# A change to a kernel

A Trainium2 kernel in raw Bass. Each change is traced through the code before it is run; then its result is given, and at the end why.

## The inputs

From the reference program:

~~~python
D_MODEL = 2048
BATCH = 1
SEQ = 256
DEPTH = 2
DEC_BATCH = 8
DEC_SEQ = 8
PAST_LEN = 2048
PAGE_SIZE = 128
N_META = 16
N_EVEN = (DEPTH + 1) // 2
N_ODD = DEPTH // 2
D_A = D_MODEL // 2
H_A = 8
BS_A = D_A // H_A
CONV_A = 4
C_RG = 8.0
D_B = D_MODEL // 2
H_B = 8
DK_B = D_B // H_B
DV_B = D_B // H_B
CHUNK_B = 64
LB_FLOOR = 1e-30
D_C = D_MODEL // 2
GROUP_C = 16
G_C = D_C // GROUP_C
P_C = 64
D_FF = ((8 * D_MODEL // 3 + 127) // 128) * 128
CONV_F = 3
EPS = 1e-6
EVEN_SPLITS = (D_A, D_A, D_B, D_B, D_B, D_B)
EVEN_SPLIT_IDX = tuple(int(v) for v in np.cumsum(EVEN_SPLITS)[:-1])
kernel_name = "hybrid_rglru_hgrn2_s5_convffn_step"
F32 = jnp.float32
~~~

The reference program's inputs, by name, type and shape:

~~~text
x_prompt: float32 [1, 256, 2048]
x_sample: float32 [8, 8, 2048]
state_a_conv: float32 [1, 8, 3, 1024]
state_a_h: float32 [1, 8, 1024]
state_b_S: float32 [1, 8, 8, 128, 128]
state_c_re: float32 [1, 8, 64, 64]
state_c_im: float32 [1, 8, 64, 64]
state_ffn_conv: float32 [2, 8, 2, 5504]
meta_tokens: float32 [16, 2048]
g_mix: float32 [2, 2048]
w_in_e: float32 [1, 2048, 6144]
conv_a_w: float32 [1, 4, 1024]
conv_a_b: float32 [1, 1024]
w_ra: float32 [1, 8, 128, 128]
b_ra: float32 [1, 8, 128]
w_ia: float32 [1, 8, 128, 128]
b_ia: float32 [1, 8, 128]
lam_a: float32 [1, 1024]
lb_logits: float32 [1, 1024]
gn_b: float32 [1, 1024]
w_out_e: float32 [1, 2048, 2048]
w_in_c: float32 [1, 2048, 1024]
lam_re: float32 [1, 64, 64]
lam_im: float32 [1, 64, 64]
log_dt: float32 [1, 64]
bmat_re: float32 [1, 64, 64, 16]
bmat_im: float32 [1, 64, 64, 16]
cmat_re: float32 [1, 64, 16, 64]
cmat_im: float32 [1, 64, 16, 64]
d_skip: float32 [1, 1024]
w_glu_v: float32 [1, 1024, 2048]
w_glu_g: float32 [1, 1024, 2048]
g_ffn: float32 [2, 2048]
w_up: float32 [2, 2048, 5504]
w_gate: float32 [2, 2048, 5504]
conv_f_w: float32 [2, 3, 5504]
conv_f_b: float32 [2, 5504]
w_down: float32 [2, 5504, 2048]
g_final: float32 [2048]
~~~

## The kernel

This version passes the check below. Parts that the changes do not touch are left out, as marked.

~~~python
import numpy as np
import concourse.bass as bass
from concourse import mybir
from contextlib import ExitStack
F32 = mybir.dt.float32
F32R = mybir.dt.float32r
U32 = mybir.dt.uint32
ALU = mybir.AluOpType
ACT = mybir.ActivationFunctionType
ds = bass.ds
P = 128
D = 2048
# ... lines 13 to 16 left out
T = TP + NS * LS
# ... lines 18 to 62 left out
        self.eng, self.sem, self.base, self.k, self.i, self.per = eng, sem, 0, 0, None, 0
# ... lines 64 to 113 left out
    for q in range(-(-total // P)):
        a, b = q * P, min(total, (q + 1) * P)
        if a < own:
            out.append((q, 0, min(b, own) - a, "p", a))
        if b > own:
            lo = max(a, own)
            out.append((q, lo - a, b - lo, "s", lo - own))
    return out
STORES_A = len(conv_row_parts(216, 24)) + 2
STORES_F = len(conv_row_parts(774, 86))
STORES_C = 4
def build(nc, a, o):
    PH, _ = plan()
    ctx = ExitStack()
    with ctx:
        def sb(name, shape, dt=F32):
            return ctx.enter_context(nc.sbuf_tensor(name, shape, dt))
        def sem(name):
            return ctx.enter_context(nc.semaphore(name))
        X = sb("X", [P, DC, T])
        raw = sb("raw", [P, RING, TW])
        wh = sb("wh", [P, RING, TW], F32R)
# ... lines 136 to 142 stand in the diff
        sq = sb("sq", [P, T])
        hlast = sb("hlast", [P, 1 + NS, HEADS])
        ncva = sb("ncva", [P, 1 + NS, 3, HEADS])
        tiny = sb("tiny", [P, 12, HEADS])
        rate, lbm, oml = tiny[:, 0, :], tiny[:, 1, :], tiny[:, 2, :]
        arena = nc.sbuf_base
        arena += -arena % 32
        def place(name, shape, at, dt=F32):
            t = nc.alloc_sbuf_tensor_at(name, shape, dt, offset=arena + at)
            size = 4 * int(np.prod(shape[1:]))
            assert arena + at + size <= nc.sbuf_usable_end, (name, arena + at + size - nc.sbuf_usable_end)
            return t, at + size + (-size % 32)
        act, at_h = place("act", [P, 16, 2, T], 0, F32R)
        h, at_u = place("h", [P, DC, 2, T], at_h, F32R)
        def union(at, *items):
            out = []
            for name, shape in items:
                t, at = place(name, shape, at)
# ... lines 161 to 173 stand in the diff
        ENDS = (AV[:, 0, 2 * P:2 * P + CH], AV[:, 1, P:P + CH])
        QS_PAST = (QS[:, 0:160].rearrange("p (q x) -> p q x", x=40)[:, :, 0:LS], QS[:, 152:248].rearrange("p (q x) -> p q x", x=24)[:, :, 0:LS])
        sqj, tsq, tss, DG = union(0, ("sqj", [P, 3, 4, D // 4]), ("tsq", [P, 3, 4]), ("tss", [P, 4]), ("DG", [P, 3, P]))
        XC, RT = union(14 * slot_bytes, ("XC", [P, T]), ("RT", [P, T]))
        UPW = 2 + TP + NS * (2 + LS)
        UP, CV, GT, AC, SF, NCF, srow, orow = union(
            at_u, ("UP", [P, UPW]), ("CV", [P, UPW]), ("GT", [P, T]), ("AC", [P, T]),
            ("SF", [P, NS * 2, FFC]), ("NCF", [P, 1 + NS, 2, FFC]), ("srow", [P, 6, P]), ("orow", [P, 7, P]))
        BT, BX, st5 = union(0, ("BT", [P, 8, STEP, 2, P]), ("BX", [P, 2, 8, P]), ("st5", [P, NS, 2, PAIRS]))
        cq, = union(14 * slot_bytes, ("cq", [P, PAIRS, C5]))
        cp, = union(at_u + 11424, ("cp", [P, PAIRS, C5]))
        m0, m1 = union(0, ("m0", [P, 2, 2 * QUARTER * BLK]), ("m1", [P, 2, 2 * QUARTER * BLK]))
        SCt, g0, g1 = union(8 * slot_bytes, ("SCt", [P, 2, PAIRS, PCH]), ("g0", [P, 2, 3, 4, PAIRS]), ("g1", [P, 2, 3, 4, PAIRS]))
        ys5, = union(8 * slot_bytes + 4352, ("ys5", [P, YS_RING, T]))
        CT3 = BX.rearrange("p r j n -> p (r j) n").rearrange("p (j r) n -> p j r n", r=2)
        xs, CT4, SC, fin5 = union(at_h, ("xs", [P, 2, PAIRS, XW]), ("CT4", [P, 8, 2, P]), ("SC", [P, PCH, 2, PAIRS]),
                                  ("fin5", [P, 1 + NS, 2, PAIRS]))
        io5o, = union(4 * 16 * P * STEP, ("io5o", [2 * PAIRS, 9, P]))
        U5, K5 = union(at_u, ("U5", [P, 8, STEP * XW]), ("K5", [P, STEP, 8, 2 * C5]))
        sp5, = union(at_u, ("sp5", [P, SPREAD_RING, 2, QUARTER, 4, CH]))
        sq5, = union(at_u + 4 * 8 * STEP * XW, ("sq5", [P, 2, QUARTER, 3, CH]))
        bp, bq = union(at_u + 4 * 8 * STEP * XW, ("bp", [P, PAIRS, C5]), ("bq", [P, PAIRS, C5]))
        A64 = ncva.rearrange("p s r c -> p (s r c)")[:, 0:3 * PAIRS].rearrange("p (k q) -> p k q", k=3)
        at_f = at_u + 18080
        CT1, CT2, C0, B2, AP5, eye5 = union(
            at_f, ("CT1", [P, 8, 2, P]), ("CT2", [P, 8, 2, P]), ("C0", [P, 2, PAIRS, C5]), ("B2", [P, 2, PAIRS, C5]),
            ("AP5", [P, 3, len(POWERS), PAIRS]), ("eye5", [P, C5]))
        C4, = union(at_f + 4 * (16 * P * 2 + 2 * PAIRS * C5), ("C4", [P, 2, PAIRS, C5]))
        skip5, = union(at_u + 4 * (8 * STEP * XW + STEP * 8 * 2 * C5), ("skip5", [P, 8, C5]))
        tw5, = union(at_u + 11424, ("tw5", [P, 2, PAIRS]))
        r5, CN, io5, Bn = union(at_f, ("r5", [PAIRS, 16, P]), ("CN", [P, 2, 8, P5]), ("io5", [2 * PAIRS, NS, P]),
                                ("Bn", [P, 2, PAIRS, C5]))
        CX, = union(at_f, ("CX", [P, 2, 8, P]))
        CTs5 = (CT1, CT2, CT3, CT4)
        GS, VT = union(at_u, ("GS", [P, T]), ("VT", [P, T]))
        yo, = union(at_h, ("yo", [P, 3, D]))
        yg, sql, rs3 = union(at_u, ("yg", [P, 2, T]), ("sql", [P, T]), ("rs3", [P, 3]))
# ... lines 211 to 214 left out
        BO = bank[7]
# ... lines 216 to 222 left out
        evac = sem("evac")
        h_hi, h_lo = sem("h_hi"), sem("h_lo")
        act_hi, act_lo = sem("act_hi"), sem("act_lo")
        ssq_added = sem("ssq_added")
        ms_done = sem("ms_done")
        ms_inv = sem("ms_inv")
        rstd = sem("rstd")
        dchain, pchain = sem("dchain"), sem("pchain")
        consts_in, gains_in, rows_in = sem("consts_in"), sem("gains_in"), sem("rows_in")
        x_in = [sem(f"x_in{g}") for g in range(4)]
        rows_t, rows_c = sem("rows_t"), sem("rows_c")
        x_t, tok_sq, diag_made = sem("x_t"), sem("tok_sq"), sem("diag_made")
        once = sem("once")
        lam_v, lam_a = sem("lam_v"), sem("lam_a")
        out_dma = sem("out_dma")
        sg, sk, gated = sem("sg"), sem("sk"), sem("gated")
        lv_ready, lv_done, lv_taken = sem("lv_ready"), sem("lv_done"), sem("lv_taken")
        ks_end, tvm, masks_made, qs_zero = sem("ks_end"), sem("tvm"), sem("masks_made"), sem("qs_zero")
        conv_in, ct, xc, gates, gates_read = sem("conv_in"), sem("ct"), sem("xc"), sem("gates"), sem("gates_read")
        aa, th, t_in, mu, b_ready, ga, oa = sem("aa"), sem("th"), sem("t_in"), sem("mu"), sem("b_ready"), sem("ga"), sem("oa")
        kt, tk_copied = sem("kt"), sem("tk_copied")
# ... lines 244 to 249 stand in the diff
        sf_in, sf_t, sf_c = sem("sf_in"), sem("sf_t"), sem("sf_c")
        nc_t, nc_c, nc_v = sem("nc_t"), sem("nc_c"), sem("nc_v")
        in5, a5v, a5a, t5, x5, x5a, x5v, st_in = (sem(n) for n in ("in5", "a5v", "a5a", "t5", "x5", "x5a", "x5v", "st_in"))
        a_made, b2_made, cx_made, c0_made, ap_made, ct_made = (sem(n) for n in ("a_made", "b2_made", "cx_made", "c0_made", "ap_made", "ct_made"))
        ct4_zero, ct4_made, c4_made, skip_made = sem("ct4_zero"), sem("ct4_made"), sem("c4_made"), sem("skip_made")
        u5_zero, bx_made, bx_used, bt_t, bt_c, k_spread, k_made = (
            sem(n) for n in ("u5_zero", "bx_made", "bx_used", "bt_t", "bt_c", "k_spread", "k_made"))
        scan5, kconv, quarters, fourth, carried, ends5, spread5, fin_made, fs_t, fs_c, y_made, y5g = (
            sem(n) for n in ("scan5", "kconv", "quarters", "fourth", "carried", "ends5", "spread5", "fin_made", "fs_t", "fs_c", "y_made", "y5g"))
        gsig = sem("gsig")
        yg_done, y_t, y_c = sem("yg_done"), sem("y_t"), sem("y_c")
        sql_made, sums, mean_inv, root, by_dve, by_act = (
            sem(n) for n in ("sql_made", "sums", "mean_inv", "root", "by_dve", "by_act"))
        block = ctx.enter_context(nc.Block())
        flat = lambda x: x.rearrange("(c p) -> c p", p=P)
        rowsets = [
            [(a["g_mix"].rearrange("l (c p) -> (l c) p", p=P), 32), (a["g_ffn"].rearrange("l (c p) -> (l c) p", p=P), 32),
             (flat(a["g_final"]), 16)],
            *[[(a["conv_f_w"].rearrange("l k (c p) -> (l k c) p", p=P)[86 * q:86 * q + 86], 86)] for q in range(3)],
            [(a["conv_f_b"].rearrange("l (c p) -> (l c) p", p=P), 86)],
            [(a["conv_a_w"][0].rearrange("k (c p) -> (k c) p", p=P), 32), (flat(a["conv_a_b"][0]), 8),
# ... lines 271 to 293 left out
        def decays(h):
            if h == 1:
                return FM[:, 0:T]
            at, n = DECAYS[h]
            return FT[:, at:at + n]
# ... lines 299 to 303 left out
        XAs, CTs = padded(XA, 3 + TP, 3 + LS), padded(CT, 3 + TP, 3 + LS)
# ... lines 305 to 391 left out
        def _(e):
            sc = nc.scalar
            def round_tile(ph, i, j):
                e.wait_ge(landed[j % RING], (ph.slot_use(i, j) + 1) * 16)
                e.wait_ge(used, ph.tile(i, j) + 1 + RING)
                sc.activation(wh[:, j % RING, :], raw[:, j % RING, :], ACT.Copy).then_inc(rounded, 1)
            def hi_of_x(ph, i, r, g, c):
                e.wait_ge(evac, ph.group(i, r) + 1 + BANK_CREDIT)
                sc.activation(part(h, c, 0), one(X, c), ACT.Copy, scale=prm[:, ds(c + g, 1)]).then_inc(h_hi, 1)
# ... lines 401 to 408 left out
            def row_columns(q):
# ... lines 410 to 412 left out
                sc.activation(prm[:, c0:c0 + w], RB[q % 4][:, 0:w], ACT.Copy).then_inc(rows_c, 1)
            def round_first(j):
                e.wait_ge(landed[j], 16)
                sc.activation(wh[:, j, :], raw[:, j, :], ACT.Copy).then_inc(rounded, 1)
            row_columns(0)
            e.wait_ge(rows_c, 1)
            for g in range(4):
                for c in range(4 * g, 4 * g + 4):
                    e.wait_ge(x_t, c + 1)
                    sc.activation(h[:, c, 0, :], XB[c % 6][:, 0:T], ACT.Copy, scale=col("g_mix", c)).then_inc(h_hi, 1)
# ... lines 423 to 425 left out
                for t, n in enumerate((P, P, T - 2 * P)):
                    ins = sc.activation(sqj[0:n, t, g, :], xin[0:n, t, g * (D // 4):(g + 1) * (D // 4)], ACT.Square,
# ... lines 428 to 440 left out
            def head(i, ended):
                n = i + 1
                for j in range(12):
# ... lines 444 to 448 left out
                    if j == 1:
                        e.wait_ge(evac, ph.group(i, 0) + 1 + BANK_CREDIT)
                        sc.activation(FM[:], FZ[:], ACT.Sigmoid).then_inc(sg, 1)
                        sc.activation(K[:, 0:T], FZ[:], ACT.Sigmoid, scale=-1.0).then_inc(sk, 1)
                    if j == 7:
                        e.wait_ge(conv_in, n)
                        sc.activation(CT[:, 0:360], XA[:, 3:363], ACT.Identity, scale=dcol("conv_a_w", i, 24),
                                      bias=dcol("conv_a_b", i)).then_inc(ct, 1)
                    if j == 8:
# ... lines 458 to 460 left out
                        for r in range(2):
                            c0 = TP + r * 4 * LS
                            ins = sc.activation(QS_PAST[r], QF[:, c0:c0 + 4 * LS].rearrange("p (q w) -> p q w", q=4), ACT.Copy)
                        ins.then_inc(past_q, 1)
                        e.wait_ge(vt, n)
                        sc.activation(TV[:, 0:2, :], BO[:, 0:256].rearrange("p (a n) -> p a n", a=2), ACT.Copy)
                        sc.activation(TV[0:80, 2, :], BO[0:80, 256:384], ACT.Copy).then_inc(tv_copied, 1)
                    if j == 9:
                        e.wait_ge(evac, ph.group(i, 4) + 1 + BANK_CREDIT)
                        sc.activation(SB[:], GB[:], ACT.Sigmoid).then_inc(sbg, 1)
                    if j == 10:
                        e.wait_ge(gates, n)
                        sc.activation(RT[:], BM[0][:, 0:T], ACT.Sigmoid, bias=dcol("b_ra", i))
                        sc.activation(IG[:], BM[1][:, 0:T], ACT.Sigmoid, bias=dcol("b_ia", i)).then_inc(gates_read, 1)
                        e.wait_ge(gates_read, n)
                        sc.activation(AA[:], RT[:], ACT.Exp, scale=tiny[:, 0, ds(i, 1)]).then_inc(aa, 1)
                        sc.activation(CT[:, 0:T], RT[:], ACT.Tanh, scale=tiny[:, 0, ds(i, 1)]).then_inc(th, 1)
                    if j == 11:
                        e.wait_ge(t_in, n)
                        sc.activation(RT[:], RT[:], ACT.Sqrt, scale=-1.0).then_inc(mu, 1)
                        e.wait_ge(past_read, n)
                        sc.activation(OT[:], BO[:, 0:P], ACT.Copy).then_inc(past_copied_out, 1)
            def keys_taken(i):
                e.wait_ge(kt, i + 1)
                sc.activation(TK[:, 0:2, :], BM[0][:, 0:256].rearrange("p (a n) -> p a n", a=2), ACT.Copy)
                sc.activation(TK[0:80, 2, :], BM[0][0:80, 256:384], ACT.Copy).then_inc(tk_copied, 1)
            def gate_made(i):
                e.wait_ge(evac, ph_head.group(i, 5) + 1 + BANK_CREDIT)
                sc.activation(GA[:], GA[:], ACT.Gelu_apprx_tanh).then_inc(ga, 1)
            def states_stored(i):
                e.wait_ge(s_done, i * NS + 2 * NS)
                e.wait_ge(sr_copied, i + 1)
                e.dma_start(o["p_b_S"][0, 0, ds(i, 1)].rearrange("a k v -> k (a v)"), SR[:]).then_inc(s_out, 16)
                e.dma_start(o["s_b_S"][0, :, ds(i, 1)].rearrange("s a k v -> k s (a v)"), SS[:]).then_inc(s_out, 16)
# ... lines 495 to 501 stand in the diff
                    keys_taken(i)
                    gate_made(i)
                if j == 1:
                    e.wait_ge(u_ready, i * 3 + 3)
                    e.wait_ge(s_out, i * 32 + 16)
                    sc.activation(SR[:], BA[0][:, 0:P], ACT.Copy).then_inc(sr_copied, 1)
                if j == 2:
                    e.wait_ge(oa, n)
                    sc.activation(part(act, i * 2, 0), HH[:], ACT.Copy).then_inc(act_hi, 1)
                if j == 5:
                    e.wait_ge(oinv, n)
                    sc.activation(SB[:], SB[:], ACT.Sqrt).then_inc(osq, 1)
                if j == 6:
                    e.wait_ge(ob, n)
                    sc.activation(part(act, i * 2 + 1, 0), OB[:], ACT.Copy).then_inc(act_hi, 1)
                    if not isinstance(i, int):
                        states_stored(i)
            head(0, False)
            with e.Fori(1, HEADS) as i:
                head(i, True)
            first = PH["wout"]
# ... lines 523 to 545 left out
            def past_copied(l, qs):
                for q in qs:
                    w = min(P, 688 - q * P)
                    e.wait_ge(sf_t, l * 6 + q + 1)
                    sc.activation(SF.rearrange("p a f -> p (a f)")[:, q * P:q * P + w], TB[q % 4][:, 0:w], ACT.Copy).then_inc(sf_c, 1)
            def last_copied(l, qs):
                for q in qs:
                    w = min(P, 774 - q * P)
                    e.wait_ge(nc_t, 3 + l * 7 + q + 1)
                    sc.activation(orow[0:w, q, :], TB[q % 4][0:w, 0:P], ACT.Copy).then_inc(nc_c, 1)
            with e.Fori(2, 4) as i:
                wout(i)
            for q in range(3):
                w = (P, 216 - P, 72)[q]
                e.wait_ge(nc_t, q + 1)
                sc.activation(orow[0:w, q, :], TB[q][0:w, 0:P], ACT.Copy).then_inc(nc_c, 1)
# ... lines 562 to 572 left out
            def to_tokens(ph, i, j):
                r = j % 2
                if j >= 2:
                    e.wait_ge(evac, ph.group(i, r) + 1 + BANK_CREDIT)
                    e.wait_ge(y_t, i * 2 + (r + 1))
                    sc.activation(yg[:, r, :], one(X, i * 2 + r), ACT.Copy, scale=prm[:, ds(i * 2 + (COL["g_final"] + r), 1)]).then_inc(yg_done, 1)
                elif not (isinstance(i, int) and i == 0):
                    e.wait_ge(y_t, i * 2 + (r + 1))
                    sc.activation(yo[:, :, ds(i * (2 * P) + (r - 2) * P, P)], bank[2 + r][:, 0:3 * P].rearrange("p (t n) -> p t n", t=3), ACT.Copy) \
                        .then_inc(y_c, 1)
            def ffn(l, gnext):
                for p, (f0, n) in enumerate(PARTS):
                    ph = PH[f"up{l}{p}"]
                    cc = l * FFC + f0
                    def up(i, first=False):
                        for j in range(4):
# ... lines 589 to 599 left out
                            if j == 3:
                                e.wait_ge(prod, i + (cc + 1))
                                sc.activation(part(act, i, 0), AC[:], ACT.Copy).then_inc(act_hi, 1)
# ... lines 603 to 608 left out
                    def down(i):
                        for j in range(4):
# ... lines 611 to 615 left out
                            if l == 0 and p == 1 and isinstance(i, int):
# ... lines 617 to 638 left out
            def poles(b, j):
# ... lines 640 to 649 left out
                if (b, j) == (4, 0):
                    e.wait_ge(t5, 2)
                    for r in range(2):
                        for hb in range(2):
                            for g in range(2):
                                rowsl = slice(g * P5, (g + 1) * P5)
                                src = bank[3 + 2 * r + hb][rowsl].rearrange("p (q g c) -> p q g c", g=2, c=C5)[:, :, g, :]
                                sc.activation(C0[rowsl, r, 16 * hb:16 * hb + 16, :], src, ACT.Copy)
                    e.wait_ge(t5, 3)
                    sc.activation(st5.rearrange("p s r k -> p (s r k)"), bank[2], ACT.Copy).then_inc(c0_made, 1)
# ... lines 660 to 664 left out
            for i in range(4):
                for j in range(4):
                    if (i, j) == (3, 2):
                        e.wait_ge(k_made, 1)
                        e.wait_ge(c4_made, 1)
                        for g in range(2):
                            ins = sc.activation(K5.rearrange("p k j n -> p (k j) n")[:, :, g * C5:(g + 1) * C5],
                                                bank[2].rearrange("p (m c) -> p m c", c=C5), ACT.Copy, scale=masks[:, g:g + 1])
# ... lines 673 to 676 left out
                    if (i, j) in BX_COPIED:
                        k = BX_COPIED.index((i, j))
                        for b in range(4):
                            r, hb = b // 2, b % 2
                            e.wait_ge(bt_t, 4 * k + b + 1)
                            sc.activation(BT[:, 4 * hb:4 * hb + 4, k, r, :], bank[3 + b].rearrange("p (j n) -> p j n", j=4),
                                          ACT.Copy).then_inc(bt_c, 1)
            for j in range(8):
                e.wait_ge(x5, j + 1)
                take_x(lambda to, x: sc.activation(to, x, ACT.Copy), j).then_inc(x5a, 1)
            e.wait_ge(ct4_zero, 1)
            for g in range(2):
                rowsl = slice(g * P5, (g + 1) * P5)
                for r in range(2):
                    ins = sc.activation(CT4[rowsl, :, r, :].rearrange("p j (q g c) -> p j q g c", q=4, g=2)[:, :, :, g, :],
                                        C4[rowsl, r].rearrange("p (j q) c -> p j q c", q=4), ACT.Copy)
            ins.then_inc(ct4_made, 1)
            e.wait_ge(scan5, 4)
            sc.activation(fin5[:, 1:1 + NS].rearrange("p s r q -> p r q s"), xs[:, :, :, XW - NS:XW], ACT.Copy)
            e.wait_ge(quarters, 1)
            sc.activation(SCt[:, :, :, 0:PCH:4], SC[:, 0:PCH:4].rearrange("p c r q -> p r q c"), ACT.Copy).then_inc(fourth, 1)
            sc.activation(fin5[:, 0], SC[:, PCH - 1], ACT.Copy).then_inc(fin_made, 1)
# ... lines 699 to 701 left out
            def ends(u):
                q = slice(u * QUARTER, (u + 1) * QUARTER)
                sc.activation(sp5[:, u % SPREAD_RING, :, :, 3, :], SCt[:, :, q, 0:CH], ACT.Copy).then_inc(ends5, 1)
            for u in range(SPREAD_RING):
                ends(u)
            for k in range(8):
# ... lines 708 to 716 left out
                sc.activation(act[:, k, 0, :], ys, ACT.Copy).then_inc(act_hi, 1)
# ... lines 718 to 730 left out
            for b, (s0, n) in enumerate(((0, 4), (4, 4), (8, 1))):
                e.wait_ge(fs_t, b + 1)
                sc.activation(io5o[:, s0:s0 + n, :].rearrange("p s n -> p (s n)"), TB[b][0:2 * PAIRS, 0:n * P], ACT.Copy).then_inc(fs_c, 1)
# ... lines 734 to 748 left out
            sc.activation(rs[:, 0:1], ones[:, 0:1], ACT.Sqrt)
# ... lines 750 to 756 left out
            for k in (2, 3, 5):
                t, rowsl, cols = PIECES[k]
                sc.activation(yo[rowsl, t, cols], yo[rowsl, t, cols], ACT.Copy, scale=rs3[rowsl, t:t + 1]).then_inc(by_act, 1)
# ... lines 760 to 762 left out
        def _(e):
            gp = nc.gpsimd
            st = Steps(e, pchain)
            def square(xc):
                st.then(gp.tensor_tensor(sq[:], xc, xc, ALU.mult))
                gp.tensor_tensor(ssq[:], ssq[:], sq[:], ALU.add).then_inc(ssq_added, 1)
            e.wait_ge(once, 1)
            e.wait_ge(rows_t, 9)
            with e.Fori(0, HEADS) as i:
                n = i + 1
                e.dma_start(WR[:, 0, :], a["w_ra"][0, ds(i, 1)].rearrange("a k n -> k (a n)")).then_inc(wr_in, 16)
                e.dma_start(WR[:, 1, :], a["w_ia"][0, ds(i, 1)].rearrange("a k n -> k (a n)")).then_inc(wr_in, 16)
# ... lines 775 to 781 left out
                gp.tensor_tensor(QF[:], Q[:], FM[:], ALU.mult).then_inc(lv_ready, 1)
                for s in range(1, NLV - 1):
# ... lines 784 to 786 left out
                    if h < 128:
                        q, k = halves_of(QF[:, 0:cols], h, 1), halves_of(K[:, 0:cols], h, 0)
                        gp.tensor_tensor(q, q, by(0), ALU.mult).then_inc(lv_ready, 1)
                        gp.tensor_tensor(k, k, by(1), ALU.mult).then_inc(lv_ready, 1)
                    else:
                        gp.tensor_tensor(K[:, 0:P], K[:, 0:P], decays(h)[:, 1:2].to_broadcast([P, P]), ALU.mult).then_inc(lv_ready, 1)
                    if s == 5:
# ... lines 794 to 796 left out
                        ends = st.mark(gp.tensor_tensor(FE[:], f, ones[:, 0:NS], ALU.mult))
                        e.dma_start(SS[:], a["state_b_S"][0, :, ds(i, 1)].rearrange("s a k v -> k s (a v)")).then_inc(ss_in, 16)
                e.wait_ge(lv_done, i * NLV + NLV)
                e.wait_ge(lv_ready, i * LVR + LVR)
                gp.tensor_tensor(K[:, 0:TP - CH], K[:, 0:TP - CH], decays(CH)[:, PCH - 1:PCH].to_broadcast([P, TP - CH]), ALU.mult)                     .then_inc(ks_end, 1)
                st.need(ends)
                e.wait_ge(tv_copied, n)
                gp.tensor_tensor(TVM[0:80], TV[0:80, 2:3, :].to_broadcast([80, NS // 2, P]),
                                 M4[0:80].unsqueeze(2).to_broadcast([80, NS // 2, P]), ALU.mult).then_inc(tvm, 1)
                e.wait_ge(gates_read, n)
                st.then(gp.tensor_tensor(IG[:], IG[:], XC[:], ALU.mult))
                e.wait_ge(mu, n)
                gp.tensor_tensor(IG[:, 1:T], IG[:, 1:T], RT[:, 1:T], ALU.mult).then_inc(b_ready, 1)
                st.leave(HEADS)
            def squares(ph, groups, norm):
                e.wait_ge(ms_done, norm)
                st.then(gp.memset(ssq[:], 0.0))
# ... lines 814 to 834 left out
            e.wait_ge(ms_done, 2)
# ... lines 836 to 845 left out
            def pole_product(to, a, b):
                gp.tensor_tensor(tw5[:, 0], a[0], b[0], ALU.mult)
                st.then(gp.tensor_tensor(tw5[:, 1], a[1], b[1], ALU.mult))
                st.then(gp.tensor_tensor(to[0], tw5[:, 0], tw5[:, 1], ALU.subtract))
# ... lines 850 to 898 left out
            e.wait_ge(ms_done, 3)
            for j0 in (0, 4):
                first, second = (t[:, 0:16 * C5].rearrange("p (q c) -> p q c", c=C5) for t in (sq, ssq))
# ... lines 902 to 914 left out
        def _(e):
            v = nc.vector
            st = Steps(e, dchain)
            def split_tile(ph, i, j):
                e.wait_ge(rounded, ph.tile(i, j) + 1 + RING)
                v.tensor_tensor(wl[:, j % RING, :], raw[:, j % RING, :], wh[:, j % RING, :].bitcast(F32), ALU.subtract) \
                    .then_inc(split, 1)
            def multiplied(ph, i, j):
                e.wait_ge(used, ph.tile(i, j) + 1 + CREDIT)
            def lo_of_x(c, g, hn):
                e.wait_ge(h_hi, hn)
                hi = part(h, c, 0).bitcast(F32)
                v.scalar_tensor_tensor(out=part(h, c, 1), in0=one(X, c), scalar=prm[:, ds(c + g, 1)], in1=hi,
                                       op0=ALU.mult, op1=ALU.subtract).then_inc(h_lo, 1)
            def norm_inverse(n):
                e.wait_ge(ms_done, n + 1)
                st.then(v.tensor_scalar(rs[:], BO[:, 0:T], 1.0 / D, EPS, ALU.mult, ALU.add))
                v.reciprocal(rs[:], rs[:]).then_inc(ms_inv, 1)
                e.wait_ge(rstd, n + 1)
            v.memset(tiny[:, 11, 0:1], 0.0).then_inc(split, CREDIT)
            v.memset(tiny[:, 11, 1:2], 0.0).then_inc(used, CREDIT)
            v.memset(tiny[:, 11, 2:3], 0.0).then_inc(evac, BANK_CREDIT)
            v.memset(tiny[:, 11, 3:4], 0.0).then_inc(inter, 1)
            v.memset(tiny[:, 11, 4:5], 0.0).then_inc(s_done, NS)
# ... lines 939 to 945 stand in the diff
            e.wait_ge(consts_in, 16)
            for w in EM_AT:
                n = P // (2 * w)
                at = EM_AT[w]
                st.then(v.tensor_reduce(EM[:, at:at + n], halves_of(ident[:], w, 0), mybir.AxisListType.X, ALU.add))
                v.tensor_copy(EM[:, at + n:at + 2 * n], EM[:, at:at + n])
                if w <= 8:
                    n3 = 40 // w if w < 8 else 1
                    v.tensor_copy(EM[:, at + 2 * n:at + 2 * n + n3], EM[:, at:at + n3])
            for j in range(4):
                v.tensor_copy(SEL[:, j * LS:(j + 1) * LS], ident[:, 40 * j:40 * j + LS])
                v.tensor_copy(SEL[:, (4 + j) * LS:(5 + j) * LS], ident[:, 24 * (j + 1):24 * (j + 1) + LS])
            for r0, u0 in ((0, 0), (32, 2), (64, 4)):
                own = ident[r0:r0 + 32, CH + u0 * LS:CH + (u0 + 4) * LS].rearrange("p (m w) -> p m w", w=LS)
                ins = v.tensor_reduce(M4[r0:r0 + 32], own, mybir.AxisListType.X, ALU.add)
            ins.then_inc(masks_made, 1)
            def split_first(j):
                e.wait_ge(rounded, j + 1)
                v.tensor_tensor(wl[:, j, :], raw[:, j, :], wh[:, j, :].bitcast(F32), ALU.subtract).then_inc(split, 1)
            for c in range(DC):
                e.wait_ge(h_hi, c + 1)
                v.tensor_copy(X[:, c, :], XB[c % 6][:, 0:T])
                v.scalar_tensor_tensor(out=h[:, c, 1, :], in0=XB[c % 6][:, 0:T], scalar=col("g_mix", c),
                                       in1=h[:, c, 0, :].bitcast(F32), op0=ALU.mult, op1=ALU.subtract).then_inc(h_lo, 1)
# ... lines 970 to 977 left out
            v.memset(XA[:, 0:3], 0.0)
            v.memset(K[:, T:3 * P], 0.0).then_inc(once, 1)
# ... lines 980 to 986 left out
            v.tensor_tensor(tiny[:, 5, :], lb, lb, ALU.subtract).then_inc(lam_v, 1)
# ... lines 988 to 990 left out
            st.then(v.tensor_tensor(tiny[:, 5, :], tiny[:, 5, :], tiny[:, 5, :], ALU.subtract))
# ... lines 992 to 1014 left out
            def head(i, ended):
                n = i + 1
                def level(s):
# ... lines 1018 to 1021 left out
                    if h < P:
                        v.memset(EM[:, 331 + s:332 + s], 0.0)
                    if h == 0:
                        v.copy_predicated(AT01, ident[:].bitcast(U32).unsqueeze(1).to_broadcast([P, 2, P]),
                                          src[:, 0:2 * P].rearrange("p (a n) -> p a n", a=2))
                        ins = v.copy_predicated(AL[0:80], ident[0:80, 0:80].bitcast(U32), src[0:80, 2 * P:T])
                    elif h < P:
                        nb = P // (2 * h)
                        pairs = AT01.rearrange("p c (b two w) -> p c b two w", two=2, w=h)[:, :, :, 1, :]
                        own = EM[:, EM_AT[h]:EM_AT[h] + 2 * nb].bitcast(U32).rearrange("p (c b) -> p c b", c=2).unsqueeze(3)
                        ins = v.copy_predicated(pairs, own.to_broadcast([P, 2, nb, h]), src[:, 0:P].rearrange("p (c b w) -> p c b w", c=2, w=h))
                        if h <= 8:
# ... lines 1034 to 1036 left out
                            ins = v.copy_predicated(halves_of(AL[0:80, 0:cols], h, 1),
                                                    EM[0:80, at:at + nb].bitcast(U32).unsqueeze(2).to_broadcast([80, nb, h]),
# ... lines 1039 to 1045 left out
                for j in range(12):
                    if ended and j == 0:
                        end_of(i - 1, -1)
                    if j == 2:
                        e.wait_ge(sk, n)
                        st.then(v.tensor_scalar(FM[:], FM[:], tiny[:, 2, ds(i, 1)], tiny[:, 1, ds(i, 1)], ALU.mult, ALU.add))
                        v.tensor_scalar(K[:, 0:T], K[:, 0:T], tiny[:, 2, ds(i, 1)], None, ALU.mult).then_inc(gated, 1)
# ... lines 1053 to 1059 left out
                    if j == 1:
                        take(i, FZ[:], 0)
                    if j == 3:
                        take(i, Q[:], 1)
                        if not ended:
                            decay_rates()
                    if j == 5:
                        take(i, V[:], 2)
                    if j == 7:
                        multiplied(ph, i, 7)
                        pv = bank[ph.bank(3)][:, 0:T]
                        v.tensor_tensor(XA[:, 3:3 + TP], pv[:, 0:TP], rs[:, 0:TP], ALU.mult)
# ... lines 1072 to 1075 left out
                        v.tensor_copy(ncva[:, 0, :, ds(i, 1)].rearrange("p r c -> p (r c)"), XA[:, TP:TP + 3])
# ... lines 1077 to 1079 left out
                        for k in (2, 1):
                            st.then(v.scalar_tensor_tensor(out=CT[:, 0:360], in0=XA[:, k:k + 360], scalar=dcol("conv_a_w", i, 8 * k),
                                                           in1=CT[:, 0:360], op0=ALU.mult, op1=ALU.add))
                        v.scalar_tensor_tensor(out=XC[:, 0:TP], in0=XA[:, 0:TP], scalar=dcol("conv_a_w", i), in1=CT[:, 0:TP],
# ... lines 1084 to 1086 left out
                    if j == 9:
                        take(i, GB[:], 4)
                    if j == 9:
                        e.wait_ge(sbg, n)
                        st.then(v.scalar_tensor_tensor(out=GB[:], in0=GB[:], scalar=dcol("gn_b", i), in1=SB[:],
                                                       op0=ALU.mult, op1=ALU.mult))
                    if j == 10:
                        e.wait_ge(th, n)
                        st.then(v.tensor_tensor(RT[:], AA[:], AA[:], ALU.mult))
                        v.scalar_tensor_tensor(out=RT[:], in0=RT[:], scalar=1.0, in1=CT[:, 0:T], op0=ALU.add, op1=ALU.mult) \
                            .then_inc(t_in, 1)
            def chain(i):
                e.wait_ge(u_ready, 3 * i + 3)
                e.wait_ge(inter, i + 2)
                for u in range(NS):
                    kv, at = (BM[0], u) if u < 2 else (BM[1], u - 2) if u < 6 else (BO, u - 6)
                    v.scalar_tensor_tensor(out=SS[:, u, :], in0=SS[:, u, :], scalar=FE[:, u:u + 1],
                                           in1=kv[:, at * P:(at + 1) * P], op0=ALU.mult, op1=ALU.add) \
                        .then_inc(s_done, 1)
            def end_of(i, j):
                n = i + 1
                if j == -1:
                    take(i, GA[:], 5)
                if j == 1:
                    e.wait_ge(b_ready, n)
                    h0 = prm[:, COL["a_h"]:COL["a_h"] + 64].rearrange("p (s c) -> p s c", c=HEADS)[:, :, ds(i, 1)].rearrange("p s c -> p (s c)")
                    st.then(v.tensor_tensor(HH[:, 0:NS], AA[:, TP:T:LS], h0, ALU.mult))
                    st.then(v.tensor_tensor(IG[:, TP:T:LS], IG[:, TP:T:LS], HH[:, 0:NS], ALU.add))
                    st.then(v.memset(AA[:, TP:T:LS], 0.0))
                    st.then(v.tensor_tensor_scan(HH[:], AA[:], IG[:], 0.0, ALU.mult, ALU.add))
                    v.tensor_copy(hlast[:, 0, ds(i, 1)], HH[:, TP - 1:TP])
                    st.then(v.tensor_copy(hlast[:, 1:1 + NS, ds(i, 1)].rearrange("p s c -> p (s c)"), HH[:, TP + LS - 1:T:LS]))
                    e.wait_ge(ga, n)
                    v.tensor_tensor(HH[:], HH[:], GA[:], ALU.mult).then_inc(oa, 1)
# ... lines 1121 to 1126 stand in the diff
                    e.wait_ge(oms, n)
                    st.then(v.tensor_scalar(SB[:], BO[:, 0:T], 1.0 / P, EPS, ALU.mult, ALU.add))
                    v.reciprocal(SB[:], SB[:]).then_inc(oinv, 1)
                if j == 6:
                    e.wait_ge(osq, n)
                    st.then(v.tensor_tensor(OB[:], OB[:], SB[:], ALU.mult))
                    v.tensor_tensor(OB[:], OB[:], GB[:], ALU.mult).then_inc(ob, 1)
                    e.wait_ge(act_hi, i * 2 + 2)
                    v.tensor_tensor(part(act, i * 2 + 1, 1), OB[:], part(act, i * 2 + 1, 0).bitcast(F32), ALU.subtract).then_inc(act_lo, 1)
            head(0, False)
            with e.Fori(1, HEADS) as i:
                st.enter(i, DVE_HEAD, 1)
                head(i, True)
                st.leave(HEADS)
            def add_to_x(ph, i, r, j, b=None):
                c = i * 2 + r
                multiplied(ph, i, j)
                v.tensor_tensor(one(X, c), one(X, c), bank[ph.bank(r) if b is None else b][:, 0:T], ALU.add).then_inc(evac, 1)
            def low_of_sum(i, r, g, norm):
                if g is not None:
                    lo_of_x(i * 2 + r, g, i * 2 + (norm * DC + r + 1))
            first = PH["wout"]
            end_of(HEADS - 1, -1)
# ... lines 1150 to 1169 left out
            def poles(b, j):
# ... lines 1171 to 1180 left out
                if (b, j) == (0, 2):
# ... lines 1182 to 1184 left out
                    st.then(v.tensor_scalar(R(8), R(8), magic, None, ALU.subtract))
# ... lines 1186 to 1202 left out
                if (b, j) == (1, 1):
# ... lines 1204 to 1210 left out
                    st.then(v.tensor_tensor(R(9), R(9), R(10), ALU.subtract))
                    v.tensor_tensor(R(9), R(9), R(14), ALU.mult).then_inc(a5v, 1)
                if (b, j) == (2, 3):
# ... lines 1214 to 1220 left out
                    st.then(v.tensor_tensor(B2[:, 0], B2[:, 0], B2[:, 1], ALU.subtract))
# ... lines 1222 to 1230 left out
            def ffn(l, gnext, norm_next):
                for p, (f0, n) in enumerate(PARTS):
# ... lines 1233 to 1236 left out
                    def up(i, first=False):
                        for j in range(4):
# ... lines 1239 to 1261 left out
                            if j == 3:
# ... lines 1263 to 1270 left out
                                v.tensor_tensor(part(act, i, 1), AC[:], part(act, i, 0).bitcast(F32), ALU.subtract).then_inc(act_lo, 1)
# ... lines 1272 to 1284 left out
                    def down(i):
                        for j in range(4):
# ... lines 1287 to 1291 left out
                            if l == 0 and p == 1 and isinstance(i, int):
# ... lines 1293 to 1391 left out
            def y_lo(k):
                e.wait_ge(act_hi, 16 + FFC + k + 1)
                v.tensor_tensor(act[:, k, 1, :], ys5[:, k % YS_RING], act[:, k, 0, :].bitcast(F32), ALU.subtract).then_inc(act_lo, 1)
# ... lines 1395 to 1426 left out
        def _(e):
            pe = nc.tensor
            def tile(ph, i, j, kn, x, b, first, last, halfway=None, t0=0, before_last=None):
                e.wait_ge(split, ph.tile(i, j) + 1 + CREDIT)
                slot, out = j % RING, bank[b][:, t0:T]
                for k in range(kn):
                    if before_last is not None and k == kn - 1:
                        before_last()
                    hi, lo = (half[:, t0:T] for half in x(k))
                    whi, wlo = wh[:, slot, k * P:(k + 1) * P], wl[:, slot, k * P:(k + 1) * P]
                    pe.matmul(out, whi, hi, start=first and k == 0, stop=False)
                    pe.matmul(out, whi, lo, start=False, stop=False)
                    ins = pe.matmul(out, wlo, hi, start=False, stop=last and k == kn - 1)
                    if halfway is not None and k == kn // 2 - 1:
                        halfway()
                ins.then_inc(used, 1)
            def free(ph, i, r):
                e.wait_ge(evac, ph.group(i, r) + (1 + BANK_CREDIT - ph.banks))
            def from_h(k0):
                return lambda k: (h[:, k0 + k, 0, :], h[:, k0 + k, 1, :])
            def from_act(k0):
# ... lines 1448 to 1454 stand in the diff
                for t, n in enumerate((P, P, T - 2 * P)):
                    ins = pe.matmul(BO[:, t * P:t * P + n], ones[0:n, :], DG[0:n, t, 0:n], start=True, stop=True)
                ins.then_inc(ms_done, 1)
            def rows_turned(q):
                w = (80, 86, 86, 86, 86, 88, 64, 96, 96)[q]
                pe.transpose(RB[q % 4][:, 0:w], rows[0:w, q, :], ident[0:w, 0:w]).then_inc(rows_t, 1)
            e.wait_ge(consts_in, 16)
            e.wait_ge(gains_in, 48)
            rows_turned(0)
            for c in range(DC):
                if c % 4 == 0:
                    e.wait_ge(x_in[c // 4], 80)
                if c >= 6:
                    e.wait_ge(h_lo, c - 5)
                for t in range(3):
                    n = (P, P, T - 2 * P)[t]
                    ins = pe.transpose(XB[c % 6][:, t * P:t * P + n], xin[0:n, t, c * P:(c + 1) * P], ident[0:n, 0:n])
                ins.then_inc(x_t, 1)
            ph = ph_head = PH["head"]
            def level(i, s):
                h, out = LEVELS[s], BA[s % 2]
# ... lines 1476 to 1482 left out
                key = lambda k: K[:, k * P:(k + 1) * P]
                if h == 0:
                    for k, w in enumerate((P, P, T - 2 * P)):
                        ins = pe.matmul(out[:, k * P:k * P + w], key(k), Q[:, k * P:k * P + w], start=True, stop=True)
                elif h < P:
                    for k in range(3 if h <= 8 else 2):
                        w = min(P, level_cols(h) - k * P)
                        ins = pe.matmul(out[:, k * P // 2:(k * P + w) // 2].rearrange("p (b w) -> p b w", w=h), key(k),
                                        halves_of(QF[:, k * P:k * P + w], h, 1), start=True, stop=True)
                elif h == P:
                    ins = pe.matmul(out[:, 0:P], key(0), QF[:, P:2 * P], start=True, stop=True)
                else:
                    for k in range(2):
                        ins = pe.matmul(out[:, k * CH:(k + 1) * CH], key(k), QF[:, 2 * P:TP], start=True, stop=True)
                ins.then_inc(lv_done, 1)
            def head(i, ended):
                n = i + 1
                for j in range(12):
# ... lines 1501 to 1525 left out
                    if j == 7:
# ... lines 1527 to 1529 left out
                        for k in range(3):
                            w = min(P, T - k * P)
                            ins = pe.transpose(BO[0:w, k * P:(k + 1) * P], V[:, k * P:k * P + w], ident[:])
                        ins.then_inc(vt, 1)
                    if j == 9:
                        e.wait_ge(xc, n)
                        e.wait_ge(wr_in, n * 32)
                        pe.matmul(BM[0][:, 0:T], WR[:, 0, :], XC[:], start=True, stop=True)
                        pe.matmul(BM[1][:, 0:T], WR[:, 1, :], XC[:], start=True, stop=True).then_inc(gates, 1)
            def past_states(i):
# ... lines 1540 to 1542 left out
                for r in range(2):
                    for q in range(4):
                        ins = pe.matmul(BO[32 * q:32 * q + 32, 0:P], QS[:, r * P + 32 * q:r * P + 32 * q + 32], SS[:, 4 * r + q, :],
                                        start=r == 0, stop=r == 1)
                ins.then_inc(past_read, 1)
            def keys_turned(i):
                e.wait_ge(ks_end, i + 1)
                e.wait_ge(gates_read, i + 1)
                for k in range(3):
                    w = min(P, T - k * P)
                    ins = pe.transpose(BM[0][0:w, k * P:(k + 1) * P], K[:, k * P:k * P + w], ident[:])
                ins.then_inc(kt, 1)
            def end_of(i, j):
                n = i + 1
                if j == 0:
                    e.wait_ge(lv_taken, n * LVT)
                    e.wait_ge(tv_copied, n)
                    e.wait_ge(past_copied_out, n)
                    pe.matmul(BO[:, 0:TP], TV[:, 0, :], AV[:, 0, :], start=True, stop=False)
                    pe.matmul(BO[:, P:TP], TV[:, 1, :], AV[:, 1, 0:P + CH], start=False, stop=True)
                    pe.matmul(BO[:, 2 * P:T], TV[0:80, 2, :], AL[0:80], start=False, stop=True, skip_group_check=True)
                    ins = pe.matmul(BO[:, TP:T], OT[:], SEL[:], start=False, stop=True, skip_group_check=True)
                    ins.then_inc(inter, 1)
                if j == 1:
                    e.wait_ge(tk_copied, n)
                    e.wait_ge(tvm, n)
                    e.wait_ge(oo, n)
                    if isinstance(i, int):
                        e.wait_ge(oinv, n)
                    for k, rn in enumerate((P, P, CH)):
                        pe.matmul(BA[0][:, 0:P], TK[0:rn, k, :], TV[0:rn, k, :], start=k == 0, stop=k == 2)
                    for out, r0, rn, m0, mn in ((BM[0], 0, 32, 0, 2), (BM[1], 32, 32, 0, 4), (BO, 64, 16, 2, 2)):
                        ins = pe.matmul(out[:, 0:mn * P], TK[r0:r0 + rn, 2, :],
                                        TVM[r0:r0 + rn, m0:m0 + mn, :].rearrange("p m v -> p (m v)"), start=True, stop=True)
                        ins.then_inc(u_ready, 1)
# ... lines 1578 to 1587 stand in the diff
            def mixed(half):
                return lambda k: (act[:, 2 * k + half, 0, :], act[:, 2 * k + half, 1, :])
            def channel(k, t):
                hi, lo = mixed(0)(k)
                whi, wlo = wh[:, t, k * P:(k + 1) * P], wl[:, t, k * P:(k + 1) * P]
                pe.matmul(bank[WOUT_BANK[t]][:, 0:T], whi, hi, start=k == 0, stop=False)
                pe.matmul(bank[WOUT_BANK[t]][:, 0:T], whi, lo, start=False, stop=False)
                return pe.matmul(bank[WOUT_BANK[t]][:, 0:T], wlo, hi, start=False, stop=False)
            def early(ph, t, then):
                e.wait_ge(split, ph.tile(0, t) + 1 + CREDIT)
                for k in range(HEADS - 1):
                    channel(k, t)
                    if k == 3:
                        then(HEADS - 1)
            def last_of(ph, t):
                channel(HEADS - 1, t).then_inc(used, 1)
            ph = PH["wout"]
            e.wait_ge(evac, ph.group(0, 0) + BANK_CREDIT - 2)
            early(ph, 0, keys_turned)
            e.wait_ge(evac, ph.group(0, 0) + BANK_CREDIT - 1)
            early(ph, 1, lambda i: end_of(i, 0))
# ... lines 1609 to 1689 left out
            def ffn(l):
                split_h = DC * (2 if l == 0 else 4)
                for p, (f0, n) in enumerate(PARTS):
# ... lines 1693 to 1711 left out
                    def down(i):
                        for j in range(4):
# ... lines 1714 to 1719 left out
                            if l == 0 and p == 1 and isinstance(i, int):
                                poles(i, j)
                            if l == 1 and p == len(PARTS) - 1 and j < 2 and not (isinstance(i, int) and i == 0):
# ... lines 1723 to 1830 left out
            for t, t0 in enumerate(OUT_T):
                pe.matmul(bank[4 + t][:, 0:1], ssq[:, t0:t0 + P], ones[:, 0:1], start=True, stop=False)
            e.wait_ge(sql_made, 1)
            for t, t0 in enumerate(OUT_T):
                ins = pe.matmul(bank[4 + t][:, 0:1], sql[:, t0:t0 + P], ones[:, 0:1], start=False, stop=True)
# ... lines 1836 to 1860 left out
~~~

## The check

Each version is built for the chip and then run in the instruction-level simulator with its race detector on. The run must end, and the outputs must be finite and agree with the reference within bounds. A version can fail by a data race, a semaphore race, a deadlock, NaN or inf, wrong values, a read of memory that it has not written, or a refusal by the build. The simulator fills memory that was never written with NaN and refuses most reads of bytes that still belong to an earlier tile.

## Change 1, to the kernel above

~~~diff
--- before.py
+++ after.py
@@ -136,7 +136,8 @@
         wl = sb("wl", [P, RING, TW], F32R)
         prm = sb("prm", [P, PCOLS])
         ident = sb("ident", [P, P])
-        ones = sb("ones", [P, P])
+        ones_r = sb("ones", [P, P], F32R)
+        ones = ones_r[:].bitcast(F32)
         masks = sb("masks", [P, 4])
         rs = sb("rs", [P, T])
         ssq = sb("ssq", [P, T])
@@ -161,13 +162,13 @@
                 out.append(t)
             return out
         xin, rows = union(at_u, ("xin", [P, 3, D]), ("rows", [P, 9, P]))
-        (XA, CT, IG, AA, HH, GA, Q, FZ, V, GB, SB, K, FM, QF, W, OB, TK, TV, TVM, WR, SS, SR, FE, FT, AV, AL, EM, M4, SEL, OT, QS) = union(
+        (XA, CT, IG, AA, HH, GA, Q, FZ, V, GB, SB, K, FM, QF, W, OB, TK, TV, TVM, WR, SS, SR, FE, FT, AV, AL, EM, M4, SEL, OT, QS, OW) = union(
             at_u, ("XA", [P, 363]), ("CT", [P, 363]), ("IG", [P, T]), ("AA", [P, T]), ("HH", [P, T]), ("GA", [P, T]),
             ("Q", [P, T]), ("FZ", [P, T]), ("V", [P, T]), ("GB", [P, T]), ("SB", [P, T]), ("K", [P, 3 * P]),
-            ("FM", [P, T]), ("QF", [P, T]), ("W", [P, T]), ("OB", [P, T]), ("TK", [P, 3, P]), ("TV", [P, 3, P]),
+            ("FM", [P, T]), ("QF", [P, T]), ("W", [P, 2, T]), ("OB", [P, T]), ("TK", [P, 3, P]), ("TV", [P, 3, P]),
             ("TVM", [P, NS // 2, P]), ("WR", [P, 2, P]), ("SS", [P, NS, P]), ("SR", [P, P]), ("FE", [P, NS]),
             ("FT", [P, 368]), ("AV", [P, 2, AVW]), ("AL", [P, T - 2 * P]), ("EM", [P, 339]), ("M4", [P, NS // 2]), ("SEL", [P, 8 * LS]), ("OT", [P, P]),
-            ("QS", [P, 2 * P]))
+            ("QS", [P, 2 * P]), ("OW", [P, T]))
         slot_bytes = 2 * T * 4
         AT01 = AV[:, :, 0:P]
         AX = AV[:, 0, P:2 * P]
@@ -244,6 +245,7 @@
         vt, tv_copied, sr_copied = sem("vt"), sem("tv_copied"), sem("sr_copied")
         past_read, past_copied_out, past_q = sem("past_read"), sem("past_copied_out"), sem("past_q")
         u_ready, s_done, inter = sem("u_ready"), sem("s_done"), sem("inter")
+        ow, ow_hi, ow_lo = sem("ow"), sem("ow_hi"), sem("ow_lo")
         sbg, oo, oms, oinv, osq, ob = sem("sbg"), sem("oo"), sem("oms"), sem("oinv"), sem("osq"), sem("ob")
         wr_in, ss_in, s_out = sem("wr_in"), sem("ss_in"), sem("s_out")
         up_in, cv0, cv2, gelu, prod = sem("up_in"), sem("cv0"), sem("cv2"), sem("gelu"), sem("prod")
@@ -495,7 +497,9 @@
             def output_taken(i):
                 e.wait_ge(inter, i + 2)
                 sc.activation(OB[:], BO[:, 0:T], ACT.Copy)
-                sc.activation(W[:], BO[:, 0:T], ACT.Square).then_inc(oo, 1)
+                sc.activation(OW[:], BO[:, 0:T], ACT.Square).then_inc(oo, 1)
+                e.wait_ge(oo, i + 1)
+                sc.activation(W[:, 0, :].bitcast(F32R), OW[:], ACT.Copy).then_inc(ow_hi, 1)
             def end_of(i, j):
                 n = i + 1
                 if j == 0:
@@ -939,7 +943,7 @@
             v.memset(tiny[:, 11, 5:6], 0.0).then_inc(s_out, 16)
             v.memset(tiny[:, 11, 6:7], 0.0).then_inc(y_t, 2)
             v.memset(tiny[:, 11, 7:8], 0.0).then_inc(y_c, 2)
-            v.memset(ones[:], 1.0)
+            v.memset(ones_r[:], 1.0)
             v.memset(AV[:], 0.0)
             v.memset(AL[:], 0.0)
             v.memset(QS[:], 0.0).then_inc(qs_zero, 1)
@@ -1121,6 +1125,8 @@
                 if j == 2:
                     chain(i)
                 if j == 3:
+                    e.wait_ge(ow_hi, n)
+                    v.tensor_tensor(W[:, 1, :].bitcast(F32R), OW[:], W[:, 0, :], ALU.subtract).then_inc(ow_lo, 1)
                     e.wait_ge(act_hi, i * 2 + 1)
                     v.tensor_tensor(part(act, i * 2, 1), HH[:], part(act, i * 2, 0).bitcast(F32), ALU.subtract).then_inc(act_lo, 1)
                 if j == 5:
@@ -1448,7 +1454,7 @@
                 return lambda k: (act[:, k0 + k, 0, :], act[:, k0 + k, 1, :])
             def mean_squares(n):
                 e.wait_ge(ssq_added, n * DC)
-                pe.matmul(BO[:, 0:T], ones[:], ssq[:], start=True, stop=True).then_inc(ms_done, 1)
+                pe.matmul(BO[:, 0:T], ones, ssq[:], start=True, stop=True).then_inc(ms_done, 1)
             def token_mean_squares():
                 e.wait_ge(diag_made, 1)
                 e.wait_ge(masks_made, 1)
@@ -1578,10 +1584,12 @@
                 if j == 3:
                     e.wait_ge(sr_copied, n)
                 if j == 5:
-                    e.wait_ge(oo, n)
+                    e.wait_ge(ow_hi, n)
                     if not isinstance(i, int):
                         e.wait_ge(s_done, n * NS + NS)
-                    pe.matmul(BO[:, 0:T], ones[:], W[:], start=True, stop=True).then_inc(oms, 1)
+                    pe.matmul(BO[:, 0:T], ones_r[:], W[:, 0, :].bitcast(F32R), start=True, stop=False)
+                    e.wait_ge(ow_lo, n)
+                    pe.matmul(BO[:, 0:T], ones_r[:], W[:, 1, :].bitcast(F32R), start=False, stop=True).then_inc(oms, 1)
             head(0, False)
             with e.Fori(1, HEADS) as i:
                 head(i, True)
~~~

### Trace

Step 1. The diff in order.
- `ones` becomes the F32R tensor `ones_r` [128,128], and `ones` becomes an F32 AP view of it.
- The head union: `W` grows from [P,T] to [P,2,T], and `OW` [P,T] is appended. Names after `W` shift.
- New semaphores `ow`, `ow_hi`, `ow_lo`; `ow` has no printed use.
- ACT `output_taken`: the square goes to `OW`, then a self wait on `oo`, then a rounded copy into `W[:,0]` with `ow_hi`.
- DVE memset of `ones_r`.
- DVE `end_of` j==3: wait `ow_hi`, write `W[:,1] = OW - W[:,0]`, increment `ow_lo`.
- PE `mean_squares`: `ones` instead of `ones[:]`.
- PE `end_of` j==5: one fp32 matmul into BO becomes two F32R matmuls, gated by `ow_hi`, then `ow_lo`.

Step 2. Sizes. `AV[:, 1, 0:P + CH]`, `TV[0:80, 2, :]` and `T - 2 * P` rows of 80 give CH=16, TP=272, NS=8, LS=8, T=336. XA at 3+272+8·11=363 agrees. A T row is 1344 bytes, a multiple of 32. The growth is 2688 bytes.

Step 3. Does the head union still fit? Bytes from `at_u`: XA and CT 2·1472=2944; nine T rows 12096 (15040); K 1536 (16576); FM, QF, old W, OB 5376 (21952); TK, TV 3072 (25024); TVM 2048 (27072); WR 1024 (28096); SS 4096 (32192); SR 512, FE 32, FT 1472 (34208); AV, taking AVW as 272 from the largest slice, 2176 (36384); AL 320, EM 1376, M4 32, SEL 256, OT 512, QS 1024 (39904). New end: 42592.
The union at `at_f = at_u + 18080` already passes the same assert: CT1 and CT2 8192 each, C0 and B2 4096 each (PAIRS=32, C5=16; `C4` at 4·(4096+1024)=20480 is B2's start, which agrees), so 18080+24576=42656, plus AP5 and eye5. That exceeds 42592, so no new high-water mark results. AVW's definition is not printed; it would have to be larger than 272 by more than AP5 and eye5 cover.

Step 4. Do shifted names collide with early data? `xin` and `rows` end at 24576+4608=29184. AV, AL and QS are memset before those are consumed. AV began at 34208 and now begins at 35552, still above. K and XA, cleared before `once`, lie before W and do not move. WR is loaded behind `rows_t, 9`. The FFN union ends at 18080, within the unshifted FM/QF region, so its overlap with the head names is unchanged. `r5`, `CN`, `io5`, `Bn` span 18080 to 38560, over W and what follows as before; their loads are left out. `OW` at 41248 lies past them.

Step 5. Is the view `ones` usable everywhere? Printed uses are `ones[:, 0:NS]`, `ones[0:n, :]`, `ones[:, 0:1]` and bare `ones`. Slicing an AP is done elsewhere, as with `AT01.rearrange(...)[...]` and `halves_of(...)`. The one writer is `v.memset(ones_r[:], 1.0)`, at the same place in the DVE queue, so the earlier guards (such as `masks_made`) keep covering it. 1.0 is exact in any rounded format. In `mean_squares` and `token_mean_squares` both operands are F32. In j==5 both are F32R, N=336, K=128, as in `tile`. A memset with an F32R output is new; the Trainium skill does not say anything against it.

Step 6. ACT, head 0. `OB` copy, then `OW` square with `oo` to 1; `e.wait_ge(oo, i + 1)` waits for 1, met by ACT's own instruction. The following copy reads `OW` only after that write has completed: the read-after-write is closed by the semaphore, not by queue order. `ow_hi` goes to 1. For i=3, `oo` waits 4; for i=7, 8. `oo` has one printed incrementer, once per head.

Step 7. DVE and PE, head n. DVE waits `ow_hi, n`; that copy started after `oo` reached n, so `OW` is complete too. It reads OW and `W[:,0]` (both from partition 0, so the two-quadrant hang rule does not apply) and writes `W[:,1]`. PE waits `ow_hi, n` before reading `W[:,0]` and `ow_lo, n` before `W[:,1]`. No unwritten byte is read.

Step 8. Reuse by the next head. Could ACT overwrite `OW` or `W[:,0]` of head i-1 too soon? `output_taken(i)` begins at `inter, i+2`, incremented by PE's BO matmul of head i, issued after head i-1's second `oms` matmul; the TensorE page states that matmuls complete in program order. That `oms` matmul waited on `ow_lo`, so DVE's reads are done as well. DVE's next `W[:,1]` write follows `e.wait_ge(oms, n)` of the previous head. Each direction is ordered.

Step 9. BO while its group is half open. The start matmul clears bits over BO's bank, the second accumulates with `start=False`, and between them PE only waits. Who else touches BO? ACT's reads finished by `oo`, which precedes `ow_hi`. The chain's reads for u≥6 are covered by `s_done, n * NS + NS` for loop heads. DVE reads BO after `oms`, now on the second matmul. No conflict.

Step 10. Deadlock in loop heads? PE j==1 waits `oo`, gives `u_ready`; DVE j==2 `chain`, then j==3 waits `ow_hi` (ACT alone) and gives `ow_lo`; PE j==5 gets `s_done` and `ow_lo`, gives `oms`; DVE j==5. ACT `output_taken` needs only `inter`. This is acyclic.

Step 11. The last head. There PE j==1 waits `oinv`, so j==5 runs before j==1, and DVE's j==5 must precede its j==2. The new need is DVE j==3 before DVE j==5. The calls at lines 1150 to 1169 are left out. If 3 precedes 5, then DVE j==1 gives `oa` and ACT j==2 gives `act_hi`. Even in j==3 the `ow_lo` part stands before the `act_hi` wait. If 5 came before 3, DVE would wait on `oms` for ever. Printed lines do not show that order, so no fault can be charged.

Step 12. Step counting: the added subtraction carries `ow_lo` and bypasses `st.then`, so DVE_HEAD counts in `st.enter` do not move.

Step 13. Values. hi plus lo recovers OW up to the rounding of the small remainder, and ones is exact. The sum over 128 partitions matches the former fp32 result closely; `1.0 / P` follows unchanged. Leaving out lo·lo terms does not arise, since ones has no low half.

Step 14. Weighing. No certain fault was found. The riskiest new access is PE's read of `W[:, 1, :]` in the middle of the accumulation, closed by `e.wait_ge(ow_lo, n)`; its remaining exposure is the unprinted order of the last head's DVE parts (a hang), then an F32R memset being refused. The forecast is that the version passes.

Verdict before the run: it passes the check (chance of passing: 80 in 100).

### Result

The version was refused by the build.

~~~text
AssertionError: memset: ap has dtype dt.float32r, which MEMSET cannot write (the compiler back end fails NEFF generation with NCC_IXCG864, an ISA check); memset a float32 bitcast of the access pattern instead, ap.bitcast(dt.float32), which fills it with the constant's float32 bits (a float32r matmul truncates the low 12 mantissa bits of whatever the tile holds)
  line 1866, in kernel: build(nc, a, o)
  line 918, in build: @block.vector
  line 946, in _: v.memset(ones_r[:], 1.0)
~~~

## Trying a fix

The message says that MEMSET cannot write an access pattern of dtype float32r. The call is `v.memset(ones_r[:], 1.0)`, line 946, in the Vector block opened at line 918. Change 1 made the tensor F32R through `ones_r = sb("ones", [P, P], F32R)` and turned the old `v.memset(ones[:], 1.0)` into a write through that F32R handle, which set off the refusal. Step 5 noticed this new form and let it pass. A repair can write the same bytes through a float32 pattern and leave the F32R handle to the two matmuls. The view `ones = ones_r[:].bitcast(F32)` already is that pattern, whereas declaring the tensor F32 again would only move the bitcast into the matmuls. No other printed memset writes an F32R tile.

~~~diff
--- before.py
+++ after.py
@@ -944,5 +944,5 @@
             v.memset(tiny[:, 11, 6:7], 0.0).then_inc(y_t, 2)
             v.memset(tiny[:, 11, 7:8], 0.0).then_inc(y_c, 2)
-            v.memset(ones_r[:], 1.0)
+            v.memset(ones, 1.0)
             v.memset(AV[:], 0.0)
             v.memset(AL[:], 0.0)
~~~

The memset now writes float32 bits over the same 128 by 128 tile, at the same place in the Vector queue. The pattern of 1.0 has zero low mantissa bits, so the F32R truncation keeps it exact. No count and no space total moves. The build had passed the placements and the Scalar and GpSimd blocks before it stopped. What remains is the unprinted order of the last head's Vector parts, and uses of `W` in left-out lines. Passing is likely. Chance of passing: 82 in 100.

The patched version deadlocked.

~~~text
DeadlockException: Deadlock detected!
simulate(): machine quiescent with 36 timeline(s) still parked — deadlock:
  core 0 I-12612: parked on SemWait { wait: SyncWait { sync_type: semaphore, id: 105, ant_name: Some("split"), wait_mode: sem_ge_reg, wait_value: None, wait_reg: Some("SP_tmp_332") }, receive_overhead_ns: 0 }
  core 0 I-1281: parked on SemWait { wait: SyncWait { sync_type: semaphore, id: 106, ant_name: Some("used"), wait_mode: sem_ge_imm, wait_value: Some(101), wait_reg: None }, receive_overhead_ns: 8 }
  core 0 I-1283: parked on DeviceAcquire { device: Engine { engine: Activation, component: WAIT_STAGE }, role: OTHER, parts: DeviceParts { mask: 65535, mode: 0 } }
  core 0 I-1284: parked on DeviceAcquire { device: Engine { engine: Activation, component: WAIT_STAGE }, role: OTHER, parts: DeviceParts { mask: 65535, mode: 0 } }
[cut]
~~~

### A second try, on top of the first

The first fault is gone: the build passed and a deadlock that it hid shows. The printed message is cut. Activation is parked on `used` at 101 by an immediate, so the head loop is behind it; eight heads of 12 tiles put this likely at the first tile of `wout`. That tile's `last_of` reads `act` chunk 14, whose low half comes from Vector `end_of` j == 3. Change 1 put `e.wait_ge(ow_hi, n)` before that half and gave `oms` a need for `ow_lo`. The left-out tail likely calls j == 5 before j == 3, or Activation rounds that tile before `output_taken`; either closes a cycle. The last head therefore needs `ow_lo` directly before its own `oms` wait, with j == 3 free of it. Looped heads got through and keep their place.

~~~diff
--- before.py
+++ after.py
@@ -1125,7 +1125,8 @@
                 if j == 2:
                     chain(i)
-                if j == 3:
+                if j == (5 if isinstance(i, int) else 3):
                     e.wait_ge(ow_hi, n)
                     v.tensor_tensor(W[:, 1, :].bitcast(F32R), OW[:], W[:, 0, :], ALU.subtract).then_inc(ow_lo, 1)
+                if j == 3:
                     e.wait_ge(act_hi, i * 2 + 1)
                     v.tensor_tensor(part(act, i * 2, 1), HH[:], part(act, i * 2, 0).bitcast(F32), ALU.subtract).then_inc(act_lo, 1)
~~~

At j == 5 Vector already waited for `oms`, which needed `oo`, and `ow_hi` follows `oo` on Activation alone. The subtraction there adds no wait that the old order could not meet. `ow_lo` still rises once per head. The new risk is a left-out Vector wait before j == 5 that needs TensorE past its own j == 5, or a parked engine hidden in the cut message. Passing is more likely than not. Chance of passing: 77 in 100.

The patched version passed the check.

The run confirms, though not on a chip, that the memset and the move of the last head's `ow_lo` subtraction cure both faults for the check. The second cause guessed at left-out lines, and the run does not tell its two orders apart. The message names Activation for I-1283 and I-1284, not for the wait on `used`; Vector's `multiplied` waits on `used` too. The last head gives up the early subtraction; `ow` stays unused.

## Why change 1 failed

Two rules decide. The first comes from the message alone: MEMSET cannot write a float32r access pattern, so a memset fill has to name the bytes as float32. Before the change `ones = sb("ones", [P, P])` took the default F32.

The second is that a Vector wait holds back everything behind it in that engine's program. Before the change, the last head's j == 3 waited only for `act_hi` before it wrote the low half of `act`. The change added to this: `ow_hi` had to come before that low half, and `oms` needed the subtraction placed there. The looped heads can meet this order. The last head's calls, at left-out lines, could not. Which of its waits closed the cycle is not printed; a j == 5 before j == 3 would do it, and so would an `output_taken` held behind a tile that needs that low half. With the subtraction directly before the last head's `oms` wait, an `output_taken` held behind such a tile closes no cycle.

The ones lose nothing in the float32r products, since 1.0 has an all-zero mantissa.

On a chip. The build refuses this version, so no program exists and nothing reaches a chip.

On a chip. The build refuses this version, so no program exists and nothing reaches a chip.

The trace in hindsight. Step 5 went wrong. It quoted the deciding line and noted that "A memset with an F32R output is new". It then left the matter because it knew of nothing against it, which treats a missing rule as permission. Step 14 named "an F32R memset being refused" as remaining exposure, but ranked it last and forecast a pass.

The printed code gave a warning. The other printed memsets write F32 tensors: `tiny`, `AV`, `AL`, `QS`, `XA`, `K`, `EM`, `AA`, `ssq`. The printed writes into the float32r tiles `wh`, `wl`, `h` and `act` are activations or Vector arithmetic.

Step 11 came near the second fault. It saw that the last head runs in another order and that a j == 5 before j == 3 would hang, and rightly said that the printed lines do not settle it. It counted the place of the `ow_lo` part before the `act_hi` wait as harmless, and did not ask what the low half of `act` behind it would hold up. The run of the first patched version showed a hang. Step 10, on the looped heads, agrees with the runs.

The recounted sums of step 3 hold: the head union ends at 42592 with AVW taken as 272, and the `at_f` union reaches 42656 before `AP5` and `eye5`.

To carry over. When a change turns a constant tile into float32r for a matmul, check the instruction that fills it as well as those that read it: the build refuses a memset through a float32r pattern and accepts one through a float32 bitcast. When it also adds a wait to a shared stage, check each order in which that stage is called, the peeled last iteration included, and what stands behind the wait.
